# A change to a kernel

A Trainium2 kernel in raw Bass. Each change is traced through the code before it is run; then its result is given, and at the end why.

## The inputs

From the reference program:

~~~python
D_MODEL = 1024
BATCH = 1
SEQ = 1024
DEPTH = 1
HEAD_DIM = 64
N_HEADS_A = 8
N_HEADS_B = 8
N_HEADS = N_HEADS_A + N_HEADS_B
D_MIX = N_HEADS * HEAD_DIM
D_A = N_HEADS_A * HEAD_DIM
D_B = N_HEADS_B * HEAD_DIM
KV_RANK_A = 128
N_KV_A = 2
R_A = N_HEADS_A // N_KV_A
N_IDX_HEADS = 8
IDX_DIM = 64
TOPK_A = 256
N_KV_B = 2
R_B = N_HEADS_B // N_KV_B
D_KV_B = N_KV_B * HEAD_DIM
CMP_BLOCK = 32
CMP_STRIDE = 16
SLC_BLOCK = 64
N_SLC = 16
WINDOW = 512
N_BUCKETS = 32
MAX_DISTANCE = 1024
Q_BLOCK_A = 128
Q_BLOCK_B = 64
EPS = 1e-6
NEG_INF = -1e30
FORCE_BONUS = 1e4
ATTN_SCALE = HEAD_DIM ** -0.5
IDX_SCALE = IDX_DIM ** -0.5
IDX_W_SCALE = N_IDX_HEADS ** -0.5
PROJ_SIZES = (
    D_A, KV_RANK_A, N_IDX_HEADS * IDX_DIM, IDX_DIM, N_IDX_HEADS, D_A,
    D_B, D_KV_B, D_KV_B, D_KV_B, D_KV_B, D_KV_B, D_KV_B, N_HEADS_B * 3, D_B,
)
D_IN = sum(PROJ_SIZES)
PROJ_SPLITS = tuple(int(v) for v in np.cumsum(PROJ_SIZES)[:-1])
kernel_name = 'hybrid_dsa_nsa_parallel_heads'
def setup_inputs(seed: int = 0) -> dict:
    key = jax.random.key(seed)
    ks = jax.random.split(key, 24)
    f32 = jnp.float32
    def nrm(k, shape, scale):
        return jax.random.normal(k, shape, f32) * scale
    def gain(k, shape):
        return 1.0 + 0.01 * jax.random.normal(k, shape, f32)
    return {
        'x': nrm(ks[0], (BATCH, SEQ, D_MODEL), 1.0),
        'rel_bias': nrm(ks[1], (N_BUCKETS, N_HEADS), 0.5),
        'norm_g': gain(ks[2], (DEPTH, D_MODEL)),
        'w_in': nrm(ks[3], (DEPTH, D_MODEL, D_IN), D_MODEL ** -0.5),
        'b_gate_b': nrm(ks[4], (DEPTH, N_HEADS_B * 3), 0.1),
        'kv_norm_a': gain(ks[5], (DEPTH, KV_RANK_A)),
        'w_kv_up_a': nrm(ks[6], (DEPTH, KV_RANK_A, 2 * N_KV_A * HEAD_DIM), KV_RANK_A ** -0.5),
        'q_norm_a': gain(ks[7], (DEPTH, HEAD_DIM)),
        'k_norm_a': gain(ks[8], (DEPTH, HEAD_DIM)),
        'q_norm_b': gain(ks[9], (DEPTH, HEAD_DIM)),
        'k_norm_cmp': gain(ks[10], (DEPTH, HEAD_DIM)),
        'k_norm_slc': gain(ks[11], (DEPTH, HEAD_DIM)),
        'k_norm_win': gain(ks[12], (DEPTH, HEAD_DIM)),
        'cmp_pos_k': nrm(ks[13], (DEPTH, CMP_BLOCK, HEAD_DIM), 0.2),
        'cmp_pos_v': nrm(ks[14], (DEPTH, CMP_BLOCK, HEAD_DIM), 0.2),
        'w_cmp_k1': nrm(ks[15], (DEPTH, CMP_BLOCK * HEAD_DIM, HEAD_DIM), (CMP_BLOCK * HEAD_DIM) ** -0.5),
        'w_cmp_k2': nrm(ks[16], (DEPTH, HEAD_DIM, HEAD_DIM), HEAD_DIM ** -0.5),
        'w_cmp_v1': nrm(ks[17], (DEPTH, CMP_BLOCK * HEAD_DIM, HEAD_DIM), (CMP_BLOCK * HEAD_DIM) ** -0.5),
        'w_cmp_v2': nrm(ks[18], (DEPTH, HEAD_DIM, HEAD_DIM), HEAD_DIM ** -0.5),
        'w_out': nrm(ks[19], (DEPTH, D_MIX, D_MODEL), D_MIX ** -0.5),
    }
def setup_inputs(seed=0):
    import zlib
    import numpy as np
    out = dict(_drawn_inputs(seed))
    spreads = {}
    factors = {'norm_g': 8.0,
     'b_gate_b': 8.0,
     'kv_norm_a': 8.0,
     'q_norm_a': 8.0,
     'k_norm_a': 8.0,
     'q_norm_b': 8.0,
     'k_norm_cmp': 28.185,
     'k_norm_slc': 8.0,
     'k_norm_win': 8.0,
     'cmp_pos_k': 8.0,
     'cmp_pos_v': 6.607}
    for name, (base, spread) in spreads.items():
        noise = np.random.default_rng([zlib.crc32(name.encode()), seed]).standard_normal(out[name].shape)
        drawn = base * np.exp(spread * noise) if base else spread * noise
        out[name] = __import__('jax').numpy.asarray(drawn.astype(out[name].dtype))
    for name, factor in factors.items():
        out[name] = (out[name] * factor).astype(out[name].dtype)
    return out
~~~

## The kernel

This version passes the check below. Parts that the changes do not touch are left out, as marked.

~~~python
import math
from contextlib import ExitStack
import numpy as np
import concourse.bass as bass
from concourse import mybir
F32 = mybir.dt.float32
F32R = mybir.dt.float32r
BF16 = mybir.dt.bfloat16
I32 = mybir.dt.int32
ALU = mybir.AluOpType
ACT = mybir.ActivationFunctionType
AX = mybir.AxisListType
P = 128
D = 1024
L = 1024
NT = L // P
KT = D // P
HD = 64
NH = 8
NG = 2
TOPK = 256
T_SEL = TOPK // P
SEL_TILES = range(T_SEL, NT)
N_SEL = NT - T_SEL
WIN = 512
WB = WIN // P
CMP_BLOCK, CMP_STRIDE = 32, 16
N_C = (L - CMP_BLOCK) // CMP_STRIDE + 1
N_BUCKETS, MAX_DISTANCE = 32, 1024
EPS = 1e-6
NEG = -1e30
BANK = 512
CW = 256
C_QA, C_CKV, C_QI, C_KI, C_WI, C_ZA = 0, 512, 640, 1152, 1216, 1224
C_QB, C_KC, C_KS, C_GB, C_ZB, C_END = 1736, 2248, 2504, 3016, 3040, 3552
LINE = L + P - 1
REP = 32
CM = 2 * 63
CLINE = CMP_STRIDE * CM
CY = N_C + (NT - 1) * (P // CMP_STRIDE)
SEL_W = [P * (i + 1) for i in SEL_TILES]
SEL_OFF = [sum(SEL_W[:n]) for n in range(N_SEL + 1)]
SEL_TOT = SEL_OFF[-1]
N_BITS = 31
def t5_bucket(dist):
    n = np.maximum(dist, 0)
    exact = N_BUCKETS // 2
    nf = np.maximum(n, 1).astype(np.float32)
    log_b = exact + (np.log(nf / np.float32(exact)) / np.float32(math.log(MAX_DISTANCE / exact))
                     * np.float32(N_BUCKETS - exact)).astype(np.int32)
    return np.where(n < exact, n, np.minimum(log_b, N_BUCKETS - 1))
def one_hot(dist):
    out = np.zeros((N_BUCKETS + 1, dist.size), np.float32)
    row = np.where(dist < 0, N_BUCKETS, t5_bucket(dist))
    out[row, np.arange(dist.size)] = 1.0
    return out
def shape_constants():
# ... lines 58 to 61 left out
    return {
# ... lines 63 to 65 left out
        "c_bits": np.tile((2.0 ** np.arange(N_BITS - 1, -1, -1, dtype=np.float32))[None], (P, 1)),
        "c_bitsi": np.tile((1 << np.arange(N_BITS - 1, -1, -1)).astype(np.int32)[None], (P, 1)),
# ... lines 68 to 70 left out
def hybrid_layer(nc, x, rel_bias, norm_g, w_in, b_gate_b, kv_norm_a, w_kv_up_a, q_norm_a, k_norm_a, q_norm_b,
# ... lines 72 to 74 left out
    with ctx:
        def sb(name, shape, dt=F32):
            return ctx.enter_context(nc.sbuf_tensor(name, shape, dt))
        def sem(name):
            return ctx.enter_context(nc.semaphore(name))
        line_dram = nc.dram_tensor("line_dram", (2 * NH, REP, LINE), F32, kind="Internal").ap()
        z_dram = nc.dram_tensor("z_dram", (NT, P, D), F32, kind="Internal").ap()
        cline_dram = nc.dram_tensor("cline_dram", (NH, CLINE), F32, kind="Internal").ap()
        def overlay(n, *names):
            views = []
            for name in names[:-1]:
                with nc.sbuf_tensor(name, [P, n], F32) as view:
                    views.append(view)
            return views + [sb(names[-1], [P, n])]
        o_ht, = overlay(8192, "ht_hi")
        hT_hi = o_ht[:, :].rearrange("p (k t) -> p k t", k=KT)
        q_st = o_ht[:, 0:2048].rearrange("p (b part h t) -> p b part h t", b=2, part=2, h=NH // NG)
        o_raw, o_parts, o_strip = overlay(8192, "w_raw", "w_parts", "strip")
        wraw, wbuf = (o[:, :].rearrange("p (b part k c) -> p b part k c", b=2, part=2, k=KT) for o in (o_raw, o_parts))
        strip = o_strip[:, :].rearrange("p (h x) -> p h x", h=NH)
        o_x, o_lo, o_z = overlay(8192, "x_in", "ht_lo", "z")
        x_in, z = (o[:, :].rearrange("p (t c) -> p t c", t=NT) for o in (o_x, o_z))
        hT_lo = o_lo[:, :].rearrange("p (t k c) -> p t k c", t=NT, k=KT)
        o_keys, r_qk = overlay(14336, "keys", "r_qk")
        qa = r_qk[:, 0:4096].rearrange("p (t c) -> p t c", t=NT)
        qb = r_qk[:, 6144:10240].rearrange("p (t c) -> p t c", t=NT)
        kaT, ksT, kwT = (o_keys[:, at:at + 2048].rearrange("p (g t) -> p g t", g=NG) for at in (4096, 10240, 12288))
        wout = r_qk[:, 6144:14336].rearrange("p (k c) -> p k c", k=KT)
        ckv = r_qk[:, 0:1024].rearrange("p (t c) -> p t c", t=NT)
        ckvT = r_qk[:, 1024:2048]
        kcT_raw = r_qk[:, 3072:7168].rearrange("p (v g t) -> p v g t", v=2, g=NG)
        kiT = r_qk[:, 4096:5120]
        qiT = r_qk[:, 6144:10240].rearrange("p (m t) -> p m t", m=NH // 2)
        relu = r_qk[:, 10240:12288].rearrange("p (b c) -> p b c", b=2)
        square = [r_qk[:, 6144 + 1024 * n:7168 + 1024 * n] for n in range(2)]
        va = sb("va", [P, NT, NG * HD])
        vs = sb("vs", [P, NT, NG * HD])
        vw = sb("vw", [P, NT, NG * HD])
        x_res = [v[:, :, :].rearrange("p t c -> p (t c)") for v in (vs, vw)]
        selmask = sb("selmask", [P, SEL_TOT], BF16)
        r_y = sb("r_y", [P, 2 * (LINE + CLINE) + 66])
        oh = r_y[0:N_BUCKETS + 1, 0:LINE + CLINE]
        lines = r_y[0:2 * NH, LINE + CLINE:2 * (LINE + CLINE)]
        score = r_y[:, 0:SEL_TOT]
        tie = r_y[:, SEL_TOT:SEL_TOT + 512].bitcast(BF16)
        unsel = r_y[:, SEL_TOT + 512:SEL_TOT + 1024].bitcast(BF16)
        ties_to = r_y[:, SEL_TOT + 1024:SEL_TOT + 2048]
        mark = [tie, unsel]
        soft = r_y[:, 0:4096].rearrange("p (b c) -> p b c", b=4)
        probT = r_y[:, 4096:5632].rearrange("p (b c) -> p b c", b=3)
        q_dup = r_y[:, 5888:6400].rearrange("p (h two d) -> p h two d", h=NH // NG, two=2)
        yT = r_y[:, 0:2048].rearrange("p (b k t) -> p b k t", b=2, k=KT)
        r_nat = sb("r_nat", [P, 3 * BANK])
        nat = r_nat[:, 0:3 * CW].rearrange("p (b c) -> p b c", b=3)
        z_out = r_nat[:, 2 * BANK:3 * BANK].rearrange("p (b c) -> p b c", b=2)
        strip_c = r_nat[:, 0:NH * CY].rearrange("p (h y) -> p h y", h=NH)
        low = r_nat[:, 2 * BANK:3 * BANK].rearrange("p (b g t) -> p b g t", b=2, g=NG)
        o_acc = r_nat[:, 960:960 + CW]
        head_o = [r_y[:, 5632:5632 + CW], r_nat[:, 1280:1280 + CW]]
        eye = sb("eye", [P, P])
        eyeb = r_nat[:, 1216:1280].bitcast(BF16)
# ... lines 136 to 144 left out
        G_QA, G_KA, G_QB, G_KC, G_KS, G_KW, G_CKV = range(7)
# ... lines 146 to 175 left out
        ps = ctx.enter_context(nc.psum_tensor("ps", [P, 8, BANK], F32))
# ... lines 177 to 220 left out
        B_PIECES = [(L - P, L), (L - 4 * P, L - P), (0, L - 4 * P)]
# ... lines 222 to 224 left out
        s_qk = sem("s_qk")
        s_lg = sem("s_lg")
        s_ex = sem("s_ex")
        s_t = sem("s_t")
        s_pta = sem("s_pta")
        s_ptd = sem("s_ptd")
        s_pv = sem("s_pv")
        s_oe = sem("s_oe")
        s_fin = sem("s_fin")
        s_wo = sem("s_wo")
        s_xr = [sem(f"s_xr{b}") for b in range(2)]
        s_yt = sem("s_yt")
        s_yta = sem("s_yta")
        s_ytd = sem("s_ytd")
        s_op = sem("s_op")
        s_oadd = sem("s_oadd")
        s_out = [sem(f"s_out{b}") for b in range(2)]
        (CH_QI0, CH_QI1, CH_SMALL, CH_KS, CH_KW, CH_KC, CH_W1, CH_QB0, CH_QB1, CH_QA0, CH_QA1, CH_Z0, CH_Z1, CH_Z2,
         CH_Z3) = range(15)
        N_CHUNKS = 15
        w_src = w_in[0].rearrange("(k p) c -> p k c", p=P)
        JJ = CMP_BLOCK // 2
        w1_src = [w.rearrange("a (jj r) c -> r (a jj) c", r=P) for w in (w_cmp_k1, w_cmp_v1)]
        w1 = wraw[:, CH_W1 % 2, 0, :, :].rearrange("p k c -> p (k c)").rearrange("p (v j c) -> p v j c", v=2, j=JJ)
        KI_AT, SMALL_AT, SMALL_W = 0, HD, P + NH + 3 * NH
# ... lines 250 to 259 left out
        SPLIT_LEAD = 0
        def chunk_arrived(c):
            return 16 * sum(chunk_count[n] for n in range(c % 2, c + 1, 2))
# ... lines 263 to 266 left out
        N_EARLY = len(units)
# ... lines 268 to 278 left out
        CHUNK_OF = {"kiT": CH_SMALL, "small": CH_SMALL, "ks": CH_KS, "kw": CH_KW, "kcT": CH_KC, "qb0": CH_QB0,
                    "qb1": CH_QB1, "qa0": CH_QA0, "qa1": CH_QA1, "z0": CH_Z0, "z1": CH_Z1, "z2": CH_Z2, "z3": CH_Z3}
        def chunk_of(u):
            if u[0] == "qiT":
                return (CH_QI0, CH_QI1)[u[1] // 2]
            return CHUNK_OF.get(u[0])
# ... lines 285 to 291 left out
        KEY_TRS = len(trs) - 2
        sjobs = [(i, h) for i in SEL_TILES for h in range(NH)]
        LAG = 3
# ... lines 295 to 327 left out
        for what, n in stage_order:
# ... lines 329 to 333 left out
        HG = NH // NG
        jobs = []
# ... lines 336 to 341 left out
        def set_of(job):
            return (job[0], job[1], job[2] // HG)
# ... lines 344 to 349 left out
        FIRST_A = jobs.index(("a", 0, 0))
        def first_block(job):
            return max(0, job[1] - WB) if job[0] == "w" else 0
# ... lines 353 to 358 left out
        chunks = [blocks[n:n + 4] for n in range(0, len(blocks), 4)]
# ... lines 360 to 364 left out
        def pt_wait(eng, k):
            if chunk_dve[k]:
                eng.wait_ge(s_ptd, sum(chunk_dve[:k + 1]))
            else:
                eng.wait_ge(s_pta, k + 1 - sum(chunk_dve[:k + 1]))
        PV_LAG = 2
        events = [("q", 0)]
        issued = 0
        for k, c in enumerate(chunks):
            while issued < len(jobs) and issued <= c[-1][0] + 2:
                if issued in first_job and stage_of[issued] + 1 < len(stages):
                    events.append(("q", stage_of[issued] + 1))
                events.append(("qk", issued))
                issued += 1
            events.append(("t", k))
            if k >= PV_LAG:
                events.append(("pv", k - PV_LAG))
        events += [("pv", k) for k in range(len(chunks) - PV_LAG, len(chunks))]
        turns = [e for e in events if e[0] in ("t", "q")]
        turn_of = {e: n for n, e in enumerate(turns)}
        def turn_wait(eng, e):
            if turn_of[e] >= 2:
                what, n = turns[turn_of[e] - 2]
                if what == "t":
                    pt_wait(eng, n)
                else:
                    eng.wait_ge(s_qlo, n + 1)
        def ends_set(n, pos):
            return pos + 1 == len(blocks) or set_of(jobs[blocks[pos + 1][0]]) != set_of(jobs[n])
# ... lines 394 to 400 left out
        N_LINE = len(line_parts)
# ... lines 402 to 409 left out
        for half in range(2):
# ... lines 411 to 416 left out
        N_FIRST, N_CONST = len(first_loads), len(const_loads)
        def key_dst(m):
            kind, t = trs[m]
            if kind == "kc":
                return kcT[:, :, :]
            return {"ks": ksT, "kw": kwT, "up": kaT}[kind][:, :, t * P:(t + 1) * P]
        def queries(kind, t):
            at = int(kind[2]) * CW
            return (qb if kind[1] == "b" else qa)[:, t, at:at + CW]
        block = ctx.enter_context(nc.Block())
        @block.sync
        def _(sp):
# ... lines 429 to 432 left out
            def load_chunk(c):
                if c - 2 == CH_W1:
                    sp.wait_ge(s_cmp, 1)
                elif c >= 2:
                    sp.wait_ge(s_pr, last_unit[c - 2] + 1)
                if c == CH_W1:
                    for v in range(2):
                        sp.dma_start(w1[:, v, :, :], w1_src[v]).then_inc(s_w[c % 2], 16)
                else:
                    for at, col, n in chunk_loads[c]:
                        sp.dma_start(wraw[:, c % 2, 0, :, at:at + n], w_src[:, :, col:col + n]).then_inc(s_w[c % 2], 16)
            def store_z(q):
                for t in range(NT):
                    sp.wait_ge(s_pre, unit_no[(f"z{q}", t, 0)] + 1)
                    sp.dma_start(z_dram[t, :, q * CW:(q + 1) * CW], z_out[:, t % 2, :])\
                      .then_inc(s_zout[t % 2], 16)
            for c in range(N_CHUNKS):
# ... lines 450 to 456 left out
                if c == 1:
                    sp.wait_ge(s_linesb, N_LINE)
                    sp.dma_start(line_dram, lines[:, 0:LINE].unsqueeze(1).to_broadcast([2 * NH, REP, LINE]))\
                      .then_inc(s_lined, 16)
                    sp.dma_start(cline_dram, lines[0:NH, LINE:LINE + CLINE]).then_inc(s_lined, 16)
                if c == CH_SMALL:
                    sp.wait_ge(s_pre, unit_no[("kiT", 0, 1)] + 1)
# ... lines 464 to 466 left out
            sp.wait_ge(s_lined, 32)
            sp.wait_ge(s_tre, len(trs))
            for pb in range(P // CMP_STRIDE):
                src = bass.AP(tensor=cline_dram.tensor, offset=7 - pb, ap=[[CM, CMP_STRIDE], [CLINE, NH], [1, CY]])
                sp.dma_start(strip_c[pb * CMP_STRIDE:(pb + 1) * CMP_STRIDE, :, :], src).then_inc(s_cstrip, 16)
            sp.wait_ge(s_pr, len(units))
            for b in range(2):
                sp.wait_ge(s_zout[b], 16 * 4 * NT // 2)
            def load_strip(line, heads, c0, c1, sem):
                h0, h1 = heads
                for b in range(P // REP):
                    src = bass.AP(tensor=line_dram.tensor, offset=line * REP * LINE + P - 1 - REP * b + c0,
                                  ap=[[LINE - 1, REP], [REP * LINE, h1 - h0], [1, c1 - c0]])
                    sp.dma_start(strip[b * REP:(b + 1) * REP, h0:h1, c0:c1], src).then_inc(sem, 16)
            for n, (c0, c1) in enumerate(B_PIECES):
                load_strip(NH, (0, NH), c0, c1, s_bstrip[n])
                if n == 0:
                    for t in range(NT):
                        sp.dma_start(z[:, t, :], z_dram[t]).then_inc(s_zin[t], 16)
            for g in range(NG):
                sp.wait_ge(s_lg, first_job[stages.index((False, NT - 1, g)) + 1])
                load_strip(g * HG, (g * HG, (g + 1) * HG), 0, L, s_astrip[g])
            sp.wait_ge(s_qk, FIRST_A)
            sp.dma_start(wout[:, :, :], w_out[0].rearrange("(k p) c -> p k c", p=P)).then_inc(s_wo, 16)
            sp.wait_ge(s_oe, set_no[("a", 0, 0)])
            for t in range(2):
                sp.dma_start(x_res[t], x[0, t * P:(t + 1) * P, :]).then_inc(s_xr[t], 16)
            for t in range(NT):
                sp.wait_ge(s_oadd, t + 1)
                sp.dma_start(out[0, t * P:(t + 1) * P, :], x_res[t % 2]).then_inc(s_out[t % 2], 16)
                if t + 2 < NT:
                    sp.wait_ge(s_out[t % 2], 16 * (t // 2 + 1))
                    sp.dma_start(x_res[t % 2], x[0, (t + 2) * P:(t + 3) * P, :]).then_inc(s_xr[t % 2], 16)
            for b in range(2):
                sp.wait_ge(s_out[b], 16 * NT // 2)
        @block.gpsimd
        def _(pool):
            chain = [0]
            def link(ins):
                chain[0] += 1
                ins.then_inc(s_gp, 1)
                pool.wait_ge(s_gp, chain[0])
            nc.gpsimd.memset(rel[N_BUCKETS:N_BUCKETS + 1, :], NEG).then_inc(s_ncst, 1)
            pool.wait_ge(s_ncst, 1)
            link(nc.gpsimd.memset(minus_half[:, :], -0.5))
            nc.gpsimd.memset(vc[:, :, :, :], 0.0).then_inc(s_zero, 1)
            pool.wait_ge(s_zero, 1)
            nc.gpsimd.memset(kc64, 0.0).then_inc(s_zero, 1)
            pool.wait_ge(s_zero, 2)
            pool.wait_ge(s_const, 16 * N_CONST)
            for n, col in enumerate((G_QA, G_QB)):
                nc.gpsimd.tensor_scalar(gain[:, col:col + 1], gain[:, col:col + 1], HD ** -0.5, None,
                                        ALU.mult).then_inc(s_ncst, 1)
                pool.wait_ge(s_ncst, n + 2)
            for n in range(2):
                pool.wait_ge(s_sqx, 4 * (n + 1))
                part = ssx[:, 4 * n:4 * n + 4]
                link(nc.gpsimd.tensor_scalar(part, part, 1.0 / D, EPS, ALU.mult, ALU.add))
                nc.gpsimd.tensor_tensor(part, part, minus_half[:, 0:4], ALU.pow).then_inc(s_rx, 1)
            def norm(n):
                kind, t = norms[n]
                if kind == "kc":
                    pool.wait_ge(s_cme, 4)
                else:
                    pool.wait_ge(s_pre, unit_no[("small" if kind == "ckv" else kind, t, 0)] + 1)
                if kind == "ckv":
                    ss, cols, w = ssq[:, n % 3, 0:1], ckv[:, t, :], P
# ... lines 534 to 562 left out
            def mask_diagonals(seen_value):
                pool.wait_ge(s_flip, seen_value)
                for n, i in enumerate(SEL_TILES):
                    d = score[:, SEL_OFF[n] + i * P:SEL_OFF[n] + (i + 1) * P]
                    nc.gpsimd.affine_select(out=d, in_=d, compare_op=ALU.is_ge, fill=NEG, base=0,
                                            pattern=[[-1, P]], channel_multiplier=1).then_inc(s_mask, 1)
                pool.wait_ge(s_mask, N_SEL * seen_value)
            def split(c):
                pool.wait_ge(s_whi, split_no[c] + 1)
                w = chunk_width[c]
                raw, lo, hi = wraw[:, c % 2, 0, :, 0:w], wbuf[:, c % 2, 0, :, 0:w], wbuf[:, c % 2, 1, :, 0:w]
                nc.gpsimd.tensor_tensor(lo.bitcast(F32R), raw, hi, ALU.subtract).then_inc(s_wlo, 1)
                pool.wait_ge(s_wlo, split_no[c] + 1)
# ... lines 576 to 595 left out
            def dup(m):
                if m:
                    pool.wait_ge(s_qt, m)
                is_a, i, g = stages[m]
                q = (qa if is_a else qb)[:, i, g * CW:(g + 1) * CW].rearrange("p (h d) -> p h d", h=HG)
                nc.gpsimd.tensor_copy(q_dup[:, :, :, :], q.unsqueeze(2).to_broadcast([P, HG, 2, HD])).then_inc(s_dup, 1)
                pool.wait_ge(s_dup, m + 1)
            def add_up(s):
                br, i, g = sets[s]
                c0 = g * CW + (0 if br == "a" else BANK)
                zy = z[:, i, c0:c0 + CW]
                if br == "c":
                    return
                pool.wait_ge(s_oe, s + 1)
                if br == "s":
                    nc.gpsimd.tensor_tensor(o_acc, o_acc, head_o[s % 2], ALU.add).then_inc(s_fin, 1)
                elif br == "w":
                    link(nc.gpsimd.tensor_tensor(o_acc, o_acc, head_o[s % 2], ALU.add))
                    pool.wait_ge(s_zin[i], 16)
                    nc.gpsimd.tensor_tensor(zy, zy, o_acc, ALU.mult).then_inc(s_fin, 1)
                else:
                    nc.gpsimd.tensor_tensor(zy, zy, head_o[s % 2], ALU.mult).then_inc(s_fin, 1)
                pool.wait_ge(s_fin, added[s])
            def make_masks():
                for b in range(2):
                    pool.wait_ge(s_zout[b], 16 * 4 * NT // 2)
                nc.gpsimd.memset(eyeb[:, :], 0.0).then_inc(s_masks, 1)
                pool.wait_ge(s_masks, 1)
                nc.gpsimd.memset(winb[:, :], 0.0).then_inc(s_masks, 1)
                pool.wait_ge(s_masks, 2)
                nc.gpsimd.affine_select(out=eyeb[:, :], in_=eyeb[:, :], compare_op=ALU.not_equal, fill=1.0, base=0,
                                        pattern=[[-1, P]], channel_multiplier=1).then_inc(s_masks, 1)
                pool.wait_ge(s_masks, 3)
                nc.gpsimd.affine_select(out=winb[:, :], in_=winb[:, :], compare_op=ALU.is_gt, fill=NEG, base=0,
                                        pattern=[[1, P]], channel_multiplier=-1).then_inc(s_masks, 1)
                pool.wait_ge(s_masks, 4)
            pool.wait_ge(s_sel, 1)
            dup(0)
            for what, n in events:
                if what == "q" and n + 1 < len(stages):
                    dup(n + 1)
                    if n == 1:
                        make_masks()
                elif what == "pv":
                    for s in ended[n]:
                        add_up(s)
        @block.scalar
        def _(act):
            sqo = [0]
            def squares(src, ss, w):
                if sqo[0] >= 2:
                    act.wait_ge(s_sqo, sqo[0] - 1)
                nc.scalar.activation(junk[0:src.shape[0], sqo[0] % 2, 0:w], src, ACT.Square,
                                     accum_out=ss).then_inc(s_sqo, 1)
                sqo[0] += 1
            for t in range(NT):
                act.wait_ge(s_x[t], 16)
                if t >= 2:
                    act.wait_ge(s_sqx, t - 1)
                nc.scalar.activation(square[t % 2], x_in[:, t, :], ACT.Square,
                                     accum_out=ssx[:, t:t + 1]).then_inc(s_sqx, 1)
            act.wait_ge(s_const, 16 * N_CONST)
            act.wait_ge(s_ncst, 3)
            def split(c):
                act.wait_ge(s_w[c % 2], chunk_arrived(c))
                w = chunk_width[c]
                nc.scalar.activation(wbuf[:, c % 2, 1, :, 0:w].bitcast(F32R), wraw[:, c % 2, 0, :, 0:w],
                                     ACT.Copy).then_inc(s_whi, 1)
            split(0)
            for c in range(2 * KT):
                act.wait_ge(s_ht, c + 1)
                half, k = divmod(c, KT)
                nc.scalar.activation(hT_hi[:, k, half * BANK:(half + 1) * BANK].bitcast(F32R), ps[:, c % 8, :], ACT.Copy,
                                     scale=gx[:, k:k + 1]).then_inc(s_hact, 1)
            split(1)
            def free_nat(n):
                if n >= 3 and norms[n - 3][0] in ("ks", "kw", "up"):
                    act.wait_ge(s_tr, tr_no[norms[n - 3]] + 1)
                elif n >= 3:
                    act.wait_ge(s_nrm, n - 2)
            def unit(u):
                kind, a, half = units[u]
                act.wait_ge(s_pr, u + 1)
                bank = ps[:, u % 4, :]
                if kind == "qiT":
                    nc.scalar.activation(qiT[:, a, half * BANK:(half + 1) * BANK], bank, ACT.Copy).then_inc(s_pre, 1)
                elif kind == "kiT":
                    nc.scalar.activation(kiT[0:HD, half * BANK:(half + 1) * BANK], bank[0:HD, :],
                                         ACT.Copy).then_inc(s_pre, 1)
                elif kind == "small":
                    n = norm_no[("ckv", a)]
# ... lines 687 to 689 left out
                    nc.scalar.activation(widx[:, a, :], bank[:, P:P + NH], ACT.Copy, scale=NH ** -0.5)
                    nc.scalar.activation(gates[:, a, :], bank[:, P + NH:P + NH + 3 * NH], ACT.Copy).then_inc(s_pre, 1)
                elif kind in ("ks", "kw", "up"):
                    n = norm_no[(kind, a)]
# ... lines 694 to 737 left out
            def compress_steps():
                act.wait_ge(s_cmp, 1)
                nc.scalar.activation(hid_c[:, :], ps[0:HD, 6:8, 256], ACT.Copy).then_inc(s_cme, 1)
                act.wait_ge(s_cme, 1)
                for v in range(2):
                    nc.scalar.activation(hid[:, v * NG:(v + 1) * NG, 0:N_C],
                                         ps[0:HD, 6 + v, 0:2 * N_C].rearrange("p (g c) -> p g c", g=NG),
                                         ACT.Gelu_apprx_tanh, bias=hid_c[:, v:v + 1]).then_inc(s_cme, 1)
            def compress_results():
# ... lines 747 to 750 left out
                for g in range(NG):
                    squares(src[:, g * HD:(g + 1) * HD], ssq[0:N_C, n % 3, g:g + 1], HD)
                act.wait_ge(s_zero, 2)
                for two in range(2):
                    nc.scalar.activation(kc[:, :, two, :], src[:, 0:P].rearrange("p (g d) -> p g d", g=NG), ACT.Copy)
# ... lines 756 to 760 left out
            def score_relu(n):
                i, h = sjobs[n]
                act.wait_ge(s_sc, n + 1)
                if n >= 2:
                    act.wait_ge(s_acc, n - 1)
                w = P * (i + 1)
                nc.scalar.activation(relu[:, n % 2, 0:w],
                                     ps[:, 4 + 2 * (n % 2):6 + 2 * (n % 2), :].rearrange("p b c -> p (b c)")[:, 0:w],
                                     ACT.Relu, scale=HD ** -0.5).then_inc(s_relu, 1)
            for step in stage_order:
# ... lines 771 to 781 left out
                elif what == "split":
                    split(n)
            act.wait_ge(s_gate, 1)
            nc.scalar.activation(gates[:, :, :], gates[:, :, :], ACT.Sigmoid).then_inc(s_gate, 1)
            for what, n in events:
                if what == "qk":
                    br, i, h = jobs[n]
                    act.wait_ge(s_lg, n + 1)
                    s = set_no[set_of(jobs[n])]
                    if br == "c":
                        v = soft[:, n % 4, 0:CW].rearrange("p (h c) -> p h c", h=HG)[:, :, 0:N_C]
                        nc.scalar.activation(v, v, ACT.Exp).then_inc(s_ex, 1)
                    else:
                        w = P * (i + 1 - first_block(jobs[n]))
                        if s >= 4 and h % HG == 0:
                            act.wait_ge(s_oe, s - 3)
                        nc.scalar.activation(soft[:, n % 4, 0:w], soft[:, n % 4, 0:w], ACT.Exp, scale=-1.0,
                                             bias=nmax[:, n % 4, 0:1],
                                             accum_out=rsum[:, s % 4, h % HG:h % HG + 1]).then_inc(s_ex, 1)
                elif what == "q":
                    act.wait_ge(s_qt, n + 1)
                    if n >= 2:
                        act.wait_ge(s_qk, first_job[n - 1])
                    g = G_QA if stages[n][0] else G_QB
                    nc.scalar.activation(q_st[:, n % 2, 0, :, :].rearrange("p h t -> p (h t)").bitcast(F32R),
                                         ps[:, 4 + turn_of[what, n] % 2, :], ACT.Copy,
                                         scale=gain[:, g:g + 1]).then_inc(s_qhi, 1)
                elif what == "t" and not chunk_dve[n]:
                    act.wait_ge(s_t, n + 1)
                    if n >= 3:
                        act.wait_ge(s_pv, n - 2)
                    nc.scalar.activation(probT[:, n % 3, :], ps[:, 4 + turn_of[what, n] % 2, :], ACT.Copy).then_inc(s_pta, 1)
            for t in range(NT):
                act.wait_ge(s_yt, 2 * t + 1)
                if t >= 2:
                    act.wait_ge(s_op, t - 1)
                nc.scalar.activation(yT[:, t % 2, 0:4, :], ps[:, 4 + 2 * (t % 2), :].rearrange("p (k t) -> p k t", k=4),
                                     ACT.Copy).then_inc(s_yta, 1)
        @block.vector
        def _(dve):
            chain = [0]
            def link(ins):
                chain[0] += 1
                ins.then_inc(s_dv, 1)
                dve.wait_ge(s_dv, chain[0])
            for n, (m, at, cn) in enumerate(line_parts):
                dve.wait_ge(s_line, n + 1)
                nc.vector.tensor_copy(lines[0:m, at:at + cn], ps[0:m, n, 0:cn]).then_inc(s_linesb, 1)
            for t in range(NT):
                dve.wait_ge(s_rx, t // 4 + 1)
                nc.vector.tensor_scalar(x_in[:, t, :], x_in[:, t, :], ssx[:, t:t + 1], None, ALU.mult).then_inc(s_h, 1)
            for c in range(2 * KT):
                dve.wait_ge(s_hact, c + 1)
                half, k = divmod(c, KT)
                nc.vector.scalar_tensor_tensor(
                    out=hT_lo[:, 4 * half:4 * half + 4, k, :].bitcast(F32R),
                    in0=ps[:, c % 8, :].rearrange("p (t c) -> p t c", t=4), scalar=gx[:, k:k + 1],
                    in1=hT_hi[:, k, half * BANK:(half + 1) * BANK].rearrange("p (t c) -> p t c", t=4),
                    op0=ALU.mult, op1=ALU.subtract).then_inc(s_hdve, 1)
            dve.wait_ge(s_pre, N_EARLY)
            nc.vector.tensor_tensor(gates[:, :, :], gates[:, :, :],
                                    bgate[:, :].unsqueeze(1).to_broadcast([P, NT, 3 * NH]), ALU.add).then_inc(s_gate, 1)
            dve.wait_ge(s_lined, 32)
            for n, (i, h) in enumerate(sjobs):
# ... lines 846 to 851 left out
                else:
                    dve.wait_ge(s_acc, n)
                    nc.vector.scalar_tensor_tensor(out=y, in0=relu[:, n % 2, 0:w], scalar=widx[:, i, h:h + 1], in1=y,
                                                   op0=ALU.mult, op1=ALU.add).then_inc(s_acc, 1)
            dve.wait_ge(s_acc, len(sjobs))
            nc.vector.memset(cur[:, :], 0).then_inc(s_flip, 1)
            dve.wait_ge(s_mask, N_SEL)
            def count(op, at, out, start=None):
                for n in range(N_SEL):
                    w = SEL_W[n]
                    if n >= 2:
                        dve.wait_ge(s_dv, chain[0] - 1)
                    chain[0] += 1
                    nc.vector.tensor_scalar(mark[n % 2][:, 0:w], score[:, SEL_OFF[n]:SEL_OFF[n] + w],
                                            0.0 if at is None else at[:, n:n + 1],
                                            None if start is None else start[:, n:n + 1],
                                            op, ALU.add, accum_out=out[:, n:n + 1]).then_inc(s_dv, 1)
                dve.wait_ge(s_dv, chain[0])
# ... lines 870 to 932 left out
            def finish(s, k):
                br, i, g = sets[s]
                r = rinv[:, s % 2, :]
                if br == "a":
                    link(nc.vector.reciprocal(r, rsum[:, s % 4, :]))
                else:
                    gate = gates[:, i, :].rearrange("p (h b) -> p h b", b=3)[:, g * HG:(g + 1) * HG, "csw".index(br)]
                    link(nc.vector.reciprocal(r, rsum[:, s % 4, :]))
                    link(nc.vector.tensor_tensor(r, r, gate, ALU.mult))
                if br == "c":
                    dst, o_ps = o_acc, ps[:, 6 + s % 2, 0:CW].rearrange("p (h d) -> p h d", h=HG)
                    if s:
                        dve.wait_ge(s_fin, added[s - 1])
                else:
                    dst = head_o[s % 2]
                    o_ps = ps[:, 6 + s % 2, :].rearrange("p (h g d) -> p h g d", h=HG, g=NG)[:, :, g, :]
                    if s >= 2 and added[s - 2]:
                        dve.wait_ge(s_fin, added[s - 2])
                dve.wait_ge(s_pv, k + 1)
                nc.vector.tensor_tensor(dst.rearrange("p (h d) -> p h d", h=HG), o_ps,
                                        r.unsqueeze(2).to_broadcast([P, HG, HD]), ALU.mult).then_inc(s_oe, 1)
            for what, n in events:
                if what == "qk":
                    br, i, h = jobs[n]
                    if n >= 3 and jobs[n - 3][0] == "c":
# ... lines 958 to 960 left out
                        link(nc.vector.tensor_reduce(rsum[:, set_no[set_of(jobs[m])] % 4, 0:HG], lg, AX.X, ALU.add))
                    dve.wait_ge(s_qk, n + 1)
                    if n >= 4:
                        dve.wait_ge(s_t, last_chunk[n - 4] + 1)
# ... lines 965 to 992 left out
                        nc.vector.tensor_copy(probT[:, k % 3, :], ps[:, 4 + turn_of[what, k] % 2, :]).then_inc(s_ptd, 1)
                elif what == "q":
                    dve.wait_ge(s_qhi, n + 1)
                    g = G_QA if stages[n][0] else G_QB
                    nc.vector.scalar_tensor_tensor(
                        out=q_st[:, n % 2, 1, :, :].rearrange("p h t -> p (h t)").bitcast(F32R),
                        in0=ps[:, 4 + turn_of[what, n] % 2, :], scalar=gain[:, g:g + 1],
                        in1=q_st[:, n % 2, 0, :, :].rearrange("p h t -> p (h t)"), op0=ALU.mult,
                        op1=ALU.subtract).then_inc(s_qlo, 1)
                else:
                    for s in ended[n]:
                        finish(s, n)
            def add_x(t):
                dve.wait_ge(s_op, t + 1)
                dve.wait_ge(s_xr[t % 2], 16 * (t // 2 + 1))
                nc.vector.tensor_tensor(x_res[t % 2], ps[:, 2 * (t % 2):2 * (t % 2) + 2, :].rearrange("p b c -> p (b c)"),
                                        x_res[t % 2], ALU.add).then_inc(s_oadd, 1)
            for t in range(NT):
                dve.wait_ge(s_yt, 2 * t + 2)
                if t >= 2:
                    dve.wait_ge(s_op, t - 1)
                nc.vector.tensor_copy(yT[:, t % 2, 4:8, :],
                                      ps[:, 5 + 2 * (t % 2), :].rearrange("p (k t) -> p k t", k=4)).then_inc(s_ytd, 1)
                if t:
                    add_x(t - 1)
            add_x(NT - 1)
        @block.tensor
        def _(pe):
            mm = nc.tensor.matmul
            pe.wait_ge(s_first, 16 * N_FIRST)
            pe.wait_ge(s_ncst, 1)
            for n, (m, at, cn) in enumerate(line_parts):
                lhs = rel[:, :] if m == 2 * NH else rel[:, NH:2 * NH]
                mm(ps[0:m, n, 0:cn], lhs, oh[:, at:at + cn], start=True, stop=True).then_inc(s_line, 1)
            pe.wait_ge(s_linesb, N_LINE)
            for c in range(2 * KT):
                half, k = divmod(c, KT)
                if k == 0:
                    pe.wait_ge(s_h, 4 * (half + 1))
                if c >= 8:
                    pe.wait_ge(s_hdve, c - 7)
# ... lines 1034 to 1036 left out
                last.then_inc(s_ht, 1)
            pe.wait_ge(s_hdve, 2 * KT)
            def unit(u):
                kind, a, half = units[u]
                if u >= 4:
                    pe.wait_ge(s_pre, u - 3)
                if kind == "up":
                    if a == 0:
                        pe.wait_ge(s_tre, 2)
                    mm(ps[:, u % 4, 0:2 * P], ckvT[:, a * P:(a + 1) * P], wup[:, :], start=True, stop=True).then_inc(s_pr, 1)
                    return
                ch = chunk_of(units[u])
# ... lines 1049 to 1120 left out
            def compress_out():
                pe.wait_ge(s_cme, 3)
                for v in range(2):
                    for g in range(NG):
                        for at in (0, HD)[0:1 + v]:
                            last = mm(ps[at:at + N_C, 6, (v * NG + g) * HD:(v * NG + g + 1) * HD],
                                      hid[:, v * NG + g, 0:N_C], w2[:, v, :], start=True, stop=True)
                last.then_inc(s_cmp, 1)
# ... lines 1129 to 1143 left out
            for what, n in events:
                if what == "qk":
# ... lines 1146 to 1156 left out
                    if br == "c":
                        for q in range(HG):
                            for part in range(2):
                                last = mm(ps[:, b0, q * HD:(q + 1) * HD], q_st[:, m % 2, part, q, :].bitcast(F32R),
                                          kcT[:, h // HG, :].bitcast(F32R), start=(part == 0), stop=(part == 1))
                        last.then_inc(s_qk, 1)
                        continue
                    kT = {"a": kaT, "s": ksT, "w": kwT}[br]
                    k0 = first_block(jobs[n]) * P
                    w = (i + 1) * P - k0
                    for b in range(0, w, BANK):
# ... lines 1168 to 1177 left out
                        elif br == "w" and i >= WB and b == 0:
                            last = mm(dst[:, 0:P], eyeb[:, :], winb[:, :], start=False, stop=True)
                    last.then_inc(s_qk, 1)
                elif what == "t":
                    pe.wait_ge(s_ex, chunks[n][-1][0] + 1)
                    turn_wait(pe, (what, n))
                    for q, (jn, h, j) in enumerate(chunks[n]):
                        dst = ps[:, 4 + turn_of[what, n] % 2, q * P:(q + 1) * P]
                        c0 = h * P if jobs[jn][0] == "c" else (j - first_block(jobs[jn])) * P
                        last = nc.tensor.transpose(dst, soft[:, jn % 4, c0:c0 + P], eye[:, :])
                    last.then_inc(s_t, 1)
                elif what == "q":
                    pe.wait_ge(s_dup, n + 1)
                    turn_wait(pe, (what, n))
                    for q in range(HG):
                        last = nc.tensor.transpose(ps[:, 4 + turn_of[what, n] % 2, q * P:(q + 1) * P],
                                                   q_dup[:, q, :, :].rearrange("p two d -> p (two d)"), eye[:, :])
                    last.then_inc(s_qt, 1)
                else:
                    pt_wait(pe, n)
                    for q, (jn, h, j) in enumerate(chunks[n]):
                        br, i, _ = jobs[jn]
                        s = set_no[set_of(jobs[jn])]
                        first = j == first_block(jobs[jn])
                        if first and h % HG == 0 and s >= 2:
                            pe.wait_ge(s_oe, s - 1)
                        cols = slice(q * P, (q + 1) * P)
                        if br == "c":
# ... lines 1206 to 1211 left out
                    last.then_inc(s_pv, 1)
            def y_transpose(t):
                for half in range(2):
                    for k in range(4):
                        c0 = (4 * half + k) * P
                        last = nc.tensor.transpose(ps[:, 4 + 2 * (t % 2) + half, k * P:(k + 1) * P], z[:, t, c0:c0 + P],
                                                   eye[:, :])
                    last.then_inc(s_yt, 1)
            pe.wait_ge(s_fin, added[-1])
            pe.wait_ge(s_wo, 16)
            y_transpose(0)
            for t in range(NT):
                if t + 1 < NT:
                    y_transpose(t + 1)
                pe.wait_ge(s_yta, t + 1)
                pe.wait_ge(s_ytd, t + 1)
                if t >= 2:
                    pe.wait_ge(s_oadd, t - 1)
                for half in range(2):
                    for k in range(KT):
                        last = mm(ps[:, 2 * (t % 2) + half, :], yT[:, t % 2, k, :], wout[:, k, half * BANK:(half + 1) * BANK],
                                  start=(k == 0), stop=(k == KT - 1))
                last.then_inc(s_op, 1)
_INS = ["x", "rel_bias", "norm_g", "w_in", "b_gate_b", "kv_norm_a", "w_kv_up_a", "q_norm_a", "k_norm_a", "q_norm_b",
        "k_norm_cmp", "k_norm_slc", "k_norm_win", "cmp_pos_k", "cmp_pos_v", "w_cmp_k1", "w_cmp_k2", "w_cmp_v1",
        "w_cmp_v2", "w_out"]
def kernel(**inputs):
    import concourse.bacc as bacc
    from concourse.bass_utils import run_bass_kernel_spmd
    nc = bacc.Bacc("TRN2", target_bir_lowering=False, num_devices=1)
    arrays = {name: np.ascontiguousarray(inputs[name]) for name in _INS} | shape_constants()
    aps = {name: nc.dram_tensor(f"in_{name}", a.shape, mybir.dt.from_np(a.dtype), kind="ExternalInput").ap()
           for name, a in arrays.items()}
    out = nc.dram_tensor("out", (1, L, D), F32, kind="ExternalOutput").ap()
    hybrid_layer(nc, out=out, **aps)
    r = run_bass_kernel_spmd(nc, [{f"in_{name}": a for name, a in arrays.items()}], core_ids=[0])
    return r.results[0]["out"]
~~~

## The check

Each version is built for the chip and then run in the instruction-level simulator with its race detector on. The run must end, and the outputs must be finite and agree with the reference within bounds. A version can fail by a data race, a semaphore race, a deadlock, NaN or inf, wrong values, a read of memory that it has not written, or a refusal by the build. The simulator fills memory that was never written with NaN and refuses most reads of bytes that still belong to an earlier tile. The race detector takes semaphore waits and drains, with what follows from them, as order. Queue order serves between TensorE's matmuls and transposes, except in the row-tile case below; on another engine it does not order a compute instruction's write after an earlier compute instruction's read, whatever the distance. It also counts as data races, when nothing orders them, two engines on one PSUM bank and 32-partition quadrant, reads included; two matmuls from different row tiles of one tiling mode into one bank and quadrant; and two Pool instructions in which different Q7 cores both read or both write the same 16 partitions, the cores being counted from each operand's start partition. A wait on an engine's compute instruction covers its earlier compute instructions. Most reads of SBUF or PSUM bytes last written under another tensor's name are refused, padding included.

## Change 1, to the kernel above

~~~diff
--- before.py
+++ after.py
@@ -86,7 +86,7 @@
                 with nc.sbuf_tensor(name, [P, n], F32) as view:
                     views.append(view)
             return views + [sb(names[-1], [P, n])]
-        o_ht, = overlay(8192, "ht_hi")
+        o_ht, o_wo1 = overlay(8192, "ht_hi", "wout_1")
         hT_hi = o_ht[:, :].rearrange("p (k t) -> p k t", k=KT)
         q_st = o_ht[:, 0:2048].rearrange("p (b part h t) -> p b part h t", b=2, part=2, h=NH // NG)
         o_raw, o_parts, o_strip = overlay(8192, "w_raw", "w_parts", "strip")
@@ -99,7 +99,11 @@
         qa = r_qk[:, 0:4096].rearrange("p (t c) -> p t c", t=NT)
         qb = r_qk[:, 6144:10240].rearrange("p (t c) -> p t c", t=NT)
         kaT, ksT, kwT = (o_keys[:, at:at + 2048].rearrange("p (g t) -> p g t", g=NG) for at in (4096, 10240, 12288))
-        wout = r_qk[:, 6144:14336].rearrange("p (k c) -> p k c", k=KT)
+        wout_raw = [o[:, at:at + 4096].rearrange("p (k c) -> p k c", k=KT) for o, at in ((r_qk, 6144), (o_wo1, 2048))]
+        wout_lo = [o[:, at:at + 4096].rearrange("p (k c) -> p k c", k=KT) for o, at in ((o_keys, 6144), (o_ht, 2048))]
+        wout_hi = [[o[:, at + 1024 * n:at + 1024 * (n + 1)].rearrange("p (k c) -> p k c", k=2) for n in range(2)]
+                   for o, at in ((o_keys, 10240), (o_keys, 12288), (o_ht, 6144), (o_ht, 0))]
+        wout_hi = [wout_hi[0] + wout_hi[1], wout_hi[2] + wout_hi[3]]
         ckv = r_qk[:, 0:1024].rearrange("p (t c) -> p t c", t=NT)
         ckvT = r_qk[:, 1024:2048]
         kcT_raw = r_qk[:, 3072:7168].rearrange("p (v g t) -> p v g t", v=2, g=NG)
@@ -112,7 +116,8 @@
         vw = sb("vw", [P, NT, NG * HD])
         x_res = [v[:, :, :].rearrange("p t c -> p (t c)") for v in (vs, vw)]
         selmask = sb("selmask", [P, SEL_TOT], BF16)
-        r_y = sb("r_y", [P, 2 * (LINE + CLINE) + 66])
+        o_yt, r_y = overlay(2 * (LINE + CLINE) + 66, "y_parts", "r_y")
+        yT = o_yt[:, 0:4096].rearrange("p (b part k t) -> p b part k t", b=2, part=2, k=KT)
         oh = r_y[0:N_BUCKETS + 1, 0:LINE + CLINE]
         lines = r_y[0:2 * NH, LINE + CLINE:2 * (LINE + CLINE)]
         score = r_y[:, 0:SEL_TOT]
@@ -123,7 +128,6 @@
         soft = r_y[:, 0:4096].rearrange("p (b c) -> p b c", b=4)
         probT = r_y[:, 4096:5632].rearrange("p (b c) -> p b c", b=3)
         q_dup = r_y[:, 5888:6400].rearrange("p (h two d) -> p h two d", h=NH // NG, two=2)
-        yT = r_y[:, 0:2048].rearrange("p (b k t) -> p b k t", b=2, k=KT)
         r_nat = sb("r_nat", [P, 3 * BANK])
         nat = r_nat[:, 0:3 * CW].rearrange("p (b c) -> p b c", b=3)
         z_out = r_nat[:, 2 * BANK:3 * BANK].rearrange("p (b c) -> p b c", b=2)
@@ -231,7 +235,9 @@
         s_pv = sem("s_pv")
         s_oe = sem("s_oe")
         s_fin = sem("s_fin")
-        s_wo = sem("s_wo")
+        s_wo = [sem(f"s_wo{n}") for n in range(2)]
+        s_ohi = sem("s_ohi")
+        s_olo = sem("s_olo")
         s_xr = [sem(f"s_xr{b}") for b in range(2)]
         s_yt = sem("s_yt")
         s_yta = sem("s_yta")
@@ -380,6 +386,10 @@
             if k >= PV_LAG:
                 events.append(("pv", k - PV_LAG))
         events += [("pv", k) for k in range(len(chunks) - PV_LAG, len(chunks))]
+        N_PIECES = KT
+        for p in range(N_PIECES):
+            at = ("qk", FIRST_A + 24 + 4 * p) if p < N_PIECES - 2 else ("t", len(chunks) - 1)
+            events.insert(events.index(at) + 1 + max(0, p - (N_PIECES - 2)), ("wout", p))
         turns = [e for e in events if e[0] in ("t", "q")]
         turn_of = {e: n for n, e in enumerate(turns)}
         def turn_wait(eng, e):
@@ -487,7 +497,9 @@
                 sp.wait_ge(s_lg, first_job[stages.index((False, NT - 1, g)) + 1])
                 load_strip(g * HG, (g * HG, (g + 1) * HG), 0, L, s_astrip[g])
             sp.wait_ge(s_qk, FIRST_A)
-            sp.dma_start(wout[:, :, :], w_out[0].rearrange("(k p) c -> p k c", p=P)).then_inc(s_wo, 16)
+            for n in range(2):
+                sp.dma_start(wout_raw[n], w_out[0, :, n * BANK:(n + 1) * BANK].rearrange("(k p) c -> p k c", p=P))\
+                  .then_inc(s_wo[n], 16)
             sp.wait_ge(s_oe, set_no[("a", 0, 0)])
             for t in range(2):
                 sp.dma_start(x_res[t], x[0, t * P:(t + 1) * P, :]).then_inc(s_xr[t], 16)
@@ -639,6 +651,13 @@
                 elif what == "pv":
                     for s in ended[n]:
                         add_up(s)
+                elif what == "wout":
+                    half, pair = divmod(n, KT // 2)
+                    pool.wait_ge(s_ohi, n + 1)
+                    k = slice(2 * pair, 2 * pair + 2)
+                    nc.gpsimd.tensor_tensor(wout_lo[half][:, k, :].bitcast(F32R), wout_raw[half][:, k, :],
+                                            wout_hi[half][pair], ALU.subtract).then_inc(s_olo, 1)
+                    pool.wait_ge(s_olo, n + 1)
         @block.scalar
         def _(act):
             sqo = [0]
@@ -798,6 +817,13 @@
                         nc.scalar.activation(soft[:, n % 4, 0:w], soft[:, n % 4, 0:w], ACT.Exp, scale=-1.0,
                                              bias=nmax[:, n % 4, 0:1],
                                              accum_out=rsum[:, s % 4, h % HG:h % HG + 1]).then_inc(s_ex, 1)
+                elif what == "wout":
+                    half, pair = divmod(n, KT // 2)
+                    act.wait_ge(s_wo[half], 16)
+                    if n == N_PIECES - 2:
+                        act.wait_ge(s_qk, len(jobs))
+                    nc.scalar.activation(wout_hi[half][pair].bitcast(F32R), wout_raw[half][:, 2 * pair:2 * pair + 2, :],
+                                         ACT.Copy).then_inc(s_ohi, 1)
                 elif what == "q":
                     act.wait_ge(s_qt, n + 1)
                     if n >= 2:
@@ -812,11 +838,13 @@
                         act.wait_ge(s_pv, n - 2)
                     nc.scalar.activation(probT[:, n % 3, :], ps[:, 4 + turn_of[what, n] % 2, :], ACT.Copy).then_inc(s_pta, 1)
             for t in range(NT):
-                act.wait_ge(s_yt, 2 * t + 1)
-                if t >= 2:
-                    act.wait_ge(s_op, t - 1)
-                nc.scalar.activation(yT[:, t % 2, 0:4, :], ps[:, 4 + 2 * (t % 2), :].rearrange("p (k t) -> p k t", k=4),
-                                     ACT.Copy).then_inc(s_yta, 1)
+                for half in range(2):
+                    act.wait_ge(s_yt, 2 * t + half + 1)
+                    if t >= 2:
+                        act.wait_ge(s_op, t - 1)
+                    nc.scalar.activation(yT[:, t % 2, 0, 4 * half:4 * half + 4, :].bitcast(F32R),
+                                         ps[:, 4 + 2 * (t % 2) + half, :].rearrange("p (k t) -> p k t", k=4),
+                                         ACT.Copy).then_inc(s_yta, 1)
         @block.vector
         def _(dve):
             chain = [0]
@@ -1008,11 +1036,12 @@
                 nc.vector.tensor_tensor(x_res[t % 2], ps[:, 2 * (t % 2):2 * (t % 2) + 2, :].rearrange("p b c -> p (b c)"),
                                         x_res[t % 2], ALU.add).then_inc(s_oadd, 1)
             for t in range(NT):
-                dve.wait_ge(s_yt, 2 * t + 2)
-                if t >= 2:
-                    dve.wait_ge(s_op, t - 1)
-                nc.vector.tensor_copy(yT[:, t % 2, 4:8, :],
-                                      ps[:, 5 + 2 * (t % 2), :].rearrange("p (k t) -> p k t", k=4)).then_inc(s_ytd, 1)
+                for half in range(2):
+                    dve.wait_ge(s_yta, 2 * t + half + 1)
+                    k = slice(4 * half, 4 * half + 4)
+                    nc.vector.tensor_tensor(yT[:, t % 2, 1, k, :].bitcast(F32R),
+                                            ps[:, 4 + 2 * (t % 2) + half, :].rearrange("p (k t) -> p k t", k=4),
+                                            yT[:, t % 2, 0, k, :], ALU.subtract).then_inc(s_ytd, 1)
                 if t:
                     add_x(t - 1)
             add_x(NT - 1)
@@ -1218,19 +1247,21 @@
                                                    eye[:, :])
                     last.then_inc(s_yt, 1)
             pe.wait_ge(s_fin, added[-1])
-            pe.wait_ge(s_wo, 16)
             y_transpose(0)
             for t in range(NT):
                 if t + 1 < NT:
                     y_transpose(t + 1)
-                pe.wait_ge(s_yta, t + 1)
-                pe.wait_ge(s_ytd, t + 1)
+                pe.wait_ge(s_ytd, 2 * t + 2)
                 if t >= 2:
                     pe.wait_ge(s_oadd, t - 1)
                 for half in range(2):
-                    for k in range(KT):
-                        last = mm(ps[:, 2 * (t % 2) + half, :], yT[:, t % 2, k, :], wout[:, k, half * BANK:(half + 1) * BANK],
-                                  start=(k == 0), stop=(k == KT - 1))
+                    if t == 0:
+                        pe.wait_ge(s_olo, N_PIECES // 2 * (half + 1))
+                    for n, (wp, yp) in enumerate(((1, 0), (1, 1), (0, 0))):
+                        for k in range(KT):
+                            w = wout_hi[half][k // 2][:, k % 2, :] if wp else wout_lo[half][:, k, :]
+                            last = mm(ps[:, 2 * (t % 2) + half, :], yT[:, t % 2, yp, k, :].bitcast(F32R), w.bitcast(F32R),
+                                      start=(n == 0 and k == 0), stop=(n == 2 and k == KT - 1))
                 last.then_inc(s_op, 1)
 _INS = ["x", "rel_bias", "norm_g", "w_in", "b_gate_b", "kv_norm_a", "w_kv_up_a", "q_norm_a", "k_norm_a", "q_norm_b",
         "k_norm_cmp", "k_norm_slc", "k_norm_win", "cmp_pos_k", "cmp_pos_v", "w_cmp_k1", "w_cmp_k2", "w_cmp_v1",
~~~

### Trace

1. The hunks in order.
 - `overlay(8192, "ht_hi", "wout_1")`: a second name over the same 8192 columns.
 - `wout` becomes `wout_raw`, `wout_lo` and `wout_hi`, in r_qk/keys and wout_1/ht_hi.
 - `r_y` gains the name `y_parts`; `yT` becomes 4096 columns with a hi and a lo part.
 - `s_wo` becomes two semaphores; `s_ohi` and `s_olo` are new.
 - `events` gains eight `("wout", p)` entries.
 - SP issues two DMAs instead of one.
 - Pool gains an `elif what == "wout"` that writes lo.
 - ACT gains an `elif what == "wout"` that writes hi.
 - ACT's yT loop takes both halves; DVE's yT loop now subtracts.
 - PE's tail uses three F32R products per half and waits on `s_ytd` and `s_olo`.

2. Column map. raw[0] is r_qk 6144..10240 and raw[1] is wout_1 2048..6144. lo[0] is keys 6144..10240 and lo[1] is ht_hi 2048..6144, each exactly over its raw. hi[0] has pieces at keys 10240, 11264, 12288 and 13312. hi[1] has pieces at ht_hi 6144, 7168, 0 and 1024. Each piece is 1024 columns viewed as [2, 512], matching two k rows of 512. No hi piece overlaps a raw.

3. Does the DMA into raw hit live data? SP first waits `s_qk, FIRST_A`. qb is read by `dup`, which feeds the q transposes, and through `s_qlo` the earlier logits; those are complete. hT_hi columns 2048..6144 were last read by the projections, and SP has passed `s_pr, len(units)`. Both DMAs are ordered.

4. Do hi pieces 6 and 7 hit q_st (ht_hi 0..2048)? ACT runs `if n == N_PIECES - 2: act.wait_ge(s_qk, len(jobs))` at n = 6, so every matmul on q_st has completed. Pieces 0..3 cover ksT and kwT, whose readers ended before `s_qk` reached FIRST_A. ACT is behind that through `s_wo`. Closed.

5. Lo on Pool: it waits `s_ohi, n + 1`, reads raw piece n under its DMA name and hi under its ACT name, and writes lo in place. Later pieces of raw keep the DMA's name. All operands are in SBUF, so Pool may take them.

6. yT: 2·2·8·128 = 4096 columns, exactly soft's range. PE passes `s_fin, added[-1]` before `y_transpose(0)`, so soft's last transposes are over, and probT begins at 4096. At t = 0 ACT writes hi after `s_yt` 1 and 2; DVE waits `s_yta` 1 and 2. DVE has one PSUM and one SBUF input, which the Trainium skill's PSUM page permits (at most one tensor input from PSUM). At t = 2, ACT waits `s_op, 1`, the end of the t = 0 matmuls. At t = 7 PE waits `s_ytd, 16`, equal to the total of 16 increments.

7. The event list. For p = 0..5 the anchor is `("qk", FIRST_A + 24 + 4 * p)`, up to FIRST_A + 44, which is inside the "a" jobs if they number 8·8 = 64. Pieces 6 and 7 go after `("t", len(chunks) - 1)` at offsets +1 and +2, in order. `turns` filters on t and q, so it is unaffected.

8. Who iterates over `events`? Pool, ACT, DVE and PE. Pool and ACT received a branch for "wout". What do DVE and PE do with it? DVE's chain is `if what == "qk"`, the t branch (partly left out), `elif what == "q"`, then
 `else: for s in ended[n]: finish(s, n)`.
 PE's chain is `if what == "qk"`, `elif what == "t"`, `elif what == "q"`, then
 `else: pt_wait(pe, n)` with the matmuls and `last.then_inc(s_pv, 1)`.
 No hunk edits either chain, and neither `else` tests for "pv". So each `("wout", p)` makes PE repeat the PV work of chunk p and makes DVE run `finish` for the sets in `ended[p]`.

9. By hand for `("wout", 0)`, after the logits of job FIRST_A + 24. PE: `pt_wait(pe, 0)` passed long ago. The `s_oe` wait, if any, is for a small value. PE then issues matmuls from probT[:, 0, :] into the output bank of an early set, 6 + s % 2, and raises `s_pv`. That slot now belongs to recent chunks. PE has issued `("t", k)` and `("pv", k - 2)`, but has not waited for the probT copy of k. When k is a multiple of 3, ACT may be writing the very slot PE reads. With p = 0..5 visiting slots 0, 1, 2, 0, 1, 2, some collision is very likely.

10. DVE at the same event, taking set 0 as ended by chunk 0 (a chunk is four blocks): `finish` waits `s_pv, 1`, satisfied since the start, then reads ps bank 6 or 7. PE is at that time accumulating "a" sets into the same two banks, and its guard `s_oe, s - 1` was counted without these reads. Nothing orders the stray DVE read against PE's writes. The Trainium skill's PSUM page says a TensorE write and a VectorE read on one bank and quadrant collide.

11. Further effects. Each stray run raises `s_pv` by one, so `act.wait_ge(s_pv, n - 2)` before a probT write, and `dve.wait_ge(s_pv, k + 1)` before reading a finished set, pass up to several chunks early. Each stray `finish` raises `s_oe`, so Pool's `pool.wait_ge(s_oe, s + 1)` passes before head_o is written. Stray PV matmuls that use vs or vw also meet the x_res DMAs, which SP issued after `s_oe, set_no[("a", 0, 0)]`.

12. Could this hang instead? The extra increments only push counts higher, and every stray wait on another engine's count is on an old value. `s_pv` rises only from PE and `s_oe` only from DVE, so no increments from different engines mix. The run does not block.

13. Could the build refuse, or a stale name be read? The stray operands are the same expressions as in ordinary PV and `finish`. Their tensors keep their names at that time: x_res is a view of vs and vw, and y_parts is not written until the tail. The left-out lines (1206 to 1211) form the PV operands, but cannot remove the visible `last.then_inc(s_pv, 1)`.

14. Weighing: the weight layout, the hi/lo split and the new tail all close. The "wout" events falling into the `else` branches of DVE and PE do not. The first consequence is unordered access: the DVE read of PSUM bank 6 or 7 against PE's accumulation, with probT and head_o close behind. Wrong values would follow if nothing flagged the race. The forecast is a data race.

Verdict before the run: it fails with a data race (chance of passing: 4 in 100).

### Result

The version failed with a data race.

~~~text
PsumBankConflict: PSUM bank conflict (core 0): PE WRITE(ps) and the earlier DVE READ(ps) both use PSUM bank 6, partitions 0-31, and nothing orders them: the earlier instruction is DVE instruction #1030 and engine PE is only synchronized with DVE instructions through #1028.
Prior Instruction I-4972 : DVE TensorTensor wait:S[s_pv]>=155 out=[dt.float32@r_y_set+5632:[[6400, 128], [1, 256]]] in=[dt.float32@ps_set+3072:[[4096, 128], [128, 4], [1, 64]], dt.float32@rinv_set:[[8, 128], [1, 4], [0, 64]]] op=AluOpType.mult  update:S[s_oe]++1
Current Instruction I-11079 :  PE Matmult wait:S[s_pta]>=1 out=[dt.float32@ps_set+3072:[[4096, 128], [1, 128]]] in=[dt.float32@vc_set:[[256, 128], [1, 128]], dt.float32@r_y_set+4096:[[6400, 128], [1, 128]]] start_tensor_calc=True stop_tensor_calc=True tile_size=(128, 128) tile_position=(0, 0) 
~~~

## Trying a fix

Steps 8 and 9 found it. `S[s_pta]>=1`, `vc_set` and probT slot 0 (r_y+4096) mark the PE matmul as the chunk 0 replay; set 0 skips the `s_oe` guard. The DVE read, waiting `s_pv`>=155, is `finish` on bank 6. Both final `else` branches need a "pv" test.

~~~diff
--- before.py
+++ after.py
@@ -1028,5 +1028,5 @@
                         in1=q_st[:, n % 2, 0, :, :].rearrange("p h t -> p (h t)"), op0=ALU.mult,
                         op1=ALU.subtract).then_inc(s_qlo, 1)
-                else:
+                elif what == "pv":
                     for s in ended[n]:
                         finish(s, n)
@@ -1223,5 +1223,5 @@
                                                    q_dup[:, q, :, :].rearrange("p two d -> p (two d)"), eye[:, :])
                     last.then_inc(s_qt, 1)
-                else:
+                elif what == "pv":
                     pt_wait(pe, n)
                     for q, (jn, h, j) in enumerate(chunks[n]):
~~~

DVE and PE now ignore "wout", so `s_pv` rises once per chunk and `s_oe` once per set, as their waits count. Every genuine "pv" event keeps its work. ACT and Pool still make the eight pieces, and PE meets them through `s_olo` at 4 and 8. The remaining risk is a second fault in the tail or the overlaid weight columns, which the first race hid; the `s_ytd`, `s_op` and name orders appear closed, so a pass is likely. Chance of passing: 90 in 100.

The patched version passed the check.

The run confirms that the two `elif what == "pv":` tests remove the reported conflict and that no second fault shows in the simulator; the patched version was not run on a chip. The patch cures the fault, since the stray work itself is gone, and gives up nothing of the change. The DVE and PE hunks were tested only together, so neither is proven alone.

## Why change 1 failed

The rule that decides the case is that two engines may not use one PSUM bank and quadrant with nothing ordering them. It comes from the message and the Trainium skill's PSUM page, which makes it a hardware error. The stray matmul could also overwrite live sums, so a chip would be harmed (not run). Before the change `events` held only "q", "qk", "t" and "pv", so each bare `else` meant "pv".

The trace in hindsight. The forecast was right. Step 8 decided it, with step 9 following the stray PE matmul of chunk 0. One step is false: step 14 says the first consequence is "the DVE read of PSUM bank 6 or 7 against PE's accumulation", meaning the stray read of step 10. The reported pair is the reverse: a regular DVE read against a stray PE write. Step 9 touched on the `s_oe` wait but followed only the probT slot. The patched version has neither the stray counts of step 11 nor the stray reads of step 10. Its pass supports the layout and tail of steps 3 to 7 in the simulator. That set 0 is ended by chunk 0, as step 10 took it, rested on left-out lines; the message is consistent with it.

To carry over. When a new kind of event is added to a list that several engines walk, check every engine's dispatch chain for a bare `else` that would run old work, with old waits, for the new kind.
